# A change to a kernel

A Trainium2 kernel in raw Bass. Each change is traced through the code before it is run; then its result is given, and at the end why.

## The inputs

From the reference program:

~~~python
D_MODEL = 1024
BATCH = 1
SEQ = 256
DEPTH = 2
D_CONV_A = 512
CONV_A_WIDTH = 3
D_CONV_B = 512
CONV_B_WIDTH = 31
N_HEADS = 16
HEAD_DIM = 64
D_ATTN = N_HEADS * HEAD_DIM
BLOCK_Q = 128
N_GROUPS = 4
EXPERTS_PER_GROUP = 8
N_EXPERTS = N_GROUPS * EXPERTS_PER_GROUP
TOP_K = 2
D_EXPERT = 512
ROW_CHUNK = 256
LN_EPS = 1e-5
DEEPNORM_ALPHA = (2 * DEPTH) ** 0.25
DEEPNORM_BETA = (8 * DEPTH) ** -0.25
N_EVEN = (DEPTH + 1) // 2
N_ODD = DEPTH // 2
D_IN_EVEN = 3 * D_CONV_A + 2 * D_CONV_B
D_MIX_EVEN = D_CONV_A + D_CONV_B
RMS_EPS = 1e-6
ROPE_THETA = 500000.0
SSD_HEAD_DIM = 64
SSD_D_INNER = D_MODEL
SSD_HEADS = SSD_D_INNER // SSD_HEAD_DIM
SSD_GROUPS = 4
SSD_D_STATE = 128
SSD_CONV = 4
SSD_CHUNK = 256
SSD_CONV_DIM = SSD_D_INNER + 2 * SSD_GROUPS * SSD_D_STATE
DIL_PAIRS = ((128, 1), (512, 4), (2048, 16))
DIL_HEAD_DIM = 64
DIL_HEADS_PER_GROUP = 8
DIL_HEADS = DIL_HEADS_PER_GROUP * len(DIL_PAIRS)
DIL_QKV = DIL_HEADS * DIL_HEAD_DIM
MOBA_HEAD_DIM = 64
def setup_inputs(seed=0):
    out = dict(first_inputs(seed))
    for name, value in second_inputs(seed + 1).items():
        if name != "x":
            out[name + "_2"] = value
    return out
def setup_inputs(seed=0):
    import zlib
    import numpy as np
    out = dict(_drawn_inputs(seed))
    spreads = {}
    factors = {'even_conv_b_bias': 3.97,
     'even_norm_b_b': 7.411,
     'router_group_b': 8.0,
     'router_expert_b': 6.291,
     'even_conv_b_2': 6.188,
     'even_q_norm_2': 8.0,
     'even_k_norm_2': 8.0,
     'odd_norm_w_2': 5.751,
     'odd_q_norm_2': 8.0,
     'odd_k_norm_2': 8.0}
    for name, (base, spread) in spreads.items():
        noise = np.random.default_rng([zlib.crc32(name.encode()), seed]).standard_normal(out[name].shape)
        drawn = base * np.exp(spread * noise) if base else spread * noise
        out[name] = jnp.asarray(drawn.astype(out[name].dtype))
    for name, factor in factors.items():
        out[name] = (out[name] * factor).astype(out[name].dtype)
    return out
~~~

## The kernel

This version passes the check below. Parts that the changes do not touch are left out, as marked.

~~~python
from contextlib import ExitStack
import numpy as np
import concourse.bass as bass
from concourse import mybir
F32 = mybir.dt.float32
I32 = mybir.dt.int32
ALU = mybir.AluOpType
ACT = mybir.ActivationFunctionType
AX = mybir.AxisListType.X
P = 128
TOK = 256
D = 1024
KT = D // P
ALPHA = 4 ** 0.25
LN_EPS, RMS_EPS = 1e-5, 1e-6
# ... lines 16 to 42 left out
CONV, MOE0, STICK, MOE1, SSD, MOBA = range(6)
# ... lines 44 to 53 left out
CONST, CONST_WORDS = layout([
# ... lines 55 to 101 left out
def build(nc, a, out, first=0, last=5):
    on = range(first, last + 1)
# ... lines 104 to 114 left out
    with ctx:
# ... lines 116 to 118 left out
        def sem(name):
            if name not in sems:
                sems[name] = ctx.enter_context(nc.semaphore(name))
            return sems[name]
        ring = sb("ring", RING * SLOT_WORDS)
        con = sb("constants_sb", CONST_WORDS)
        par = sb("params_sb", PARAM_WORDS)
        x_w = sb("x_tok", 2 * D)
# ... lines 127 to 129 left out
        arena = sb("arena", ARENA)
        ps = ctx.enter_context(nc.psum_tensor("ps", [P, 8, 512], F32))
        def bank(b):
            return ps[:, b, :]
        def C(name):
            return con[:, CONST[name][0]:CONST[name][1]]
        def Q(name):
            return par[:, PARAM[name][0]:PARAM[name][1]]
# ... lines 138 to 145 left out
        ident, ones = C("ident"), C("ones")
# ... lines 147 to 152 left out
        slot4 = [ring[:, s * SLOT_WORDS:(s + 1) * SLOT_WORDS].rearrange("p (k n) -> p k n", k=4)
                 for s in range(RING)]
        sm = Region(whole=sb("small", 640), size=640)
# ... lines 156 to 161 stand in the diff
        gate = sm(2, "p (t n) -> p t n", t=2)
        g1h = sm(8, "p (t n) -> p t n", t=2)
        tie4 = sm(8, "p (t n) -> p t n", t=2)
        picked = sm(64, "p (t g j) -> p t g j", t=2, g=4)
        el = sm(16, "p (t n) -> p t n", t=2)
        tie8 = sm(16, "p (t n) -> p t n", t=2)
        top = sm(4, "p (n t o) -> p n t o", n=2, t=2)
        one_hot = sm(32, "p (n t j) -> p n t j", n=2, t=2)
        dexp = sm(2, "p (t n) -> p t n", t=2)
        w12 = sm(4, "p (n t o) -> p n t o", n=2, t=2)
        s8 = sm(16, "p (t n) -> p t n", t=2)
        w8 = sm(16, "p (t n) -> p t n", t=2)
        s32 = sm(64, "p (t n) -> p t n", t=2)
        wt32 = sm(64, "p (t n) -> p t n", t=2)
        rankm = sm(72, "p (t n) -> p t n", t=2)
        cnt_f = sm(1)
        ge_m = sm(8, "p (t n) -> p t n", t=2)
        gap, gidx = sm(2), sm(2)
# ... lines 180 to 194 left out
        def wait_x(eng, stage, tiles=(0, 1)):
            for t in tiles:
                if stage == first:
                    eng.wait_ge(x_in, 32)
                else:
                    eng.wait_ge(x_ready[t], stage - first)
# ... lines 201 to 205 left out
            def add(self, ins):
                ins.then_inc(self.sem, 1)
                self.n += 1
# ... lines 209 to 213 left out
            def run(self, ins):
                self.add(ins)
                self.settle()
# ... lines 217 to 258 left out
        dt_v = [ss_s[:, 32 * n:32 * n + 32].rearrange("p (t h) -> p t h", t=2) for n in range(8)]
# ... lines 260 to 279 left out
        at_h = at_qk
# ... lines 281 to 305 left out
        def _(sp):
            sp.dma_start(con[:, 0:P], a["constants"][:, 0:P]).then_inc(x_in, 16)
# ... lines 308 to 365 left out
            def small_loads():
                sp.dma_start(con[:, P:], a["constants"][:, P:]).then_inc(const_in, 16)
# ... lines 368 to 378 left out
            for t in range(2):
                sp.wait_ge(x_ready[t], len(on))
# ... lines 381 to 383 left out
        def _(pool):
            step = Steps(pool, "pool_step")
            def rotate(grp, gains):
                mul = ALU.mult
                for w in range(2):
# ... lines 389 to 407 left out
                    x1, x2 = qk[:, :, :, 0:8], qk[:, :, :, 8:16]
# ... lines 409 to 419 left out
            for n, stage in enumerate(on):
                if stage <= MOE1:
# ... lines 422 to 427 left out
                    for k, v in enumerate((a[f"ln_{kind}_g"], a[f"ln_{kind}_b"])):
                        pool.dma_start(lnr[:, k, :], v[stage // 2:stage // 2 + 1, :]
                                       .broadcast_to([P, D])).then_inc(ln_in, 16)
# ... lines 431 to 435 left out
                if stage == MOBA:
# ... lines 437 to 439 left out
        def _(pe):
            def transposes(name, src, ready=lambda t, kk: None, tiles=(0, 1)):
                for b in range(2 * tiles[0], 2 * tiles[-1] + 2):
                    t, kk = b // 2, b % 2
                    ready(t, kk)
                    for j in range(4):
                        k = 4 * kk + j
                        ins = pe.transpose(bank(b)[:, j * P:(j + 1) * P],
                                           src[:, t, k * P:(k + 1) * P], ident)
                    ins.then_inc(transposed, 1)
            def wait_T(name, n=4):
                pe.wait_ge(moved_T, 4 * turn[name] + n)
            def normed(stage):
                def ready(t, kk):
                    if kk == 0 and stage != first:
                        pe.wait_ge(sem("x_half"), 2 * (stage - first - 1) + t + 1)
                    elif stage != first or kk == 0:
                        wait_x(pe, stage, (t,))
                return ready
            def channels(g, b0):
                arrive(pe, g)
                w = slot8[slot(g)]
                for m in range(4):
                    o = ps[:, b0 + m // 2, (m % 2) * TOK:(m % 2 + 1) * TOK]
                    for k in range(KT):
                        ins = pe.matmul(o, w[:, k, m * P:(m + 1) * P], xT[:, k, :],
                                        start=(k == 0), stop=(k == KT - 1))
                ins.then_inc(chunk_done, 1)
            def tokens(g, b0):
                arrive(pe, g)
                w = slot8[slot(g)]
                for t in range(2):
                    for k in range(KT):
# ... lines 473 to 478 stand in the diff
                        pe.matmul(bank(2 * t + n), scale, x[:, t, n * 512:(n + 1) * 512],
                                  start=True, stop=False, skip_group_check=True)
            def output_tile(g0, n_chunks, mixT, scale, c, t, seeded=False, parts=(0, 1)):
                if c == 0 and scale is not None and not seeded:
                    residual(scale, (t,))
# ... lines 484 to 486 left out
                for n in parts:
                    for k in range(4):
                        ins = pe.matmul(bank(2 * t + n), mixT[:, 4 * c + k, t * P:(t + 1) * P],
                                        w[:, k, n * 512:(n + 1) * 512],
                                        start=(scale is None and c == 0 and k == 0),
                                        stop=(c == n_chunks - 1 and k == 3),
                                        skip_group_check=True)
# ... lines 494 to 497 left out
            def output(g0, n_chunks, mixT, scale, first_chunk=0, before=lambda c, t: None):
                for c in range(first_chunk, n_chunks):
                    for t in range(2):
                        before(c, t)
                        output_tile(g0, n_chunks, mixT, scale, c, t)
            def conv_mixers():
                g = base[CONV]
                transposes("x0", x, lambda t, kk: wait_x(pe, CONV, (t,)))
                wait_T("x0")
                channels(g, 4)
                channels(g + 1, 6)
                pe.wait_ge(const_in, 32)
                pe.wait_ge(sem("cv_sig"), 1)
                channels(g + 2, 4)
                pe.wait_ge(sem("cv_gated"), 1)
                channels(g + 3, 6)
                pe.wait_ge(sem("cv_a_out"), 1)
                channels(g + 4, 4)
# ... lines 516 to 540 left out
            def moe_round(tag, rnd, chunk, arrived, peeled, place):
                def s(name):
                    return sem(f"{tag}_{name}")
                def gather(half, ks=range(4)):
                    for k in ks:
                        for t in range(2):
                            kk = 4 * half + k
# ... lines 548 to 557 left out
                def quad(i, chunk_at):
# ... lines 559 to 563 left out
                    def up(e):
                        if e >= 2:
                            pe.wait_ge(s("hidden_turned"), i * QUAD + (n2 * QUAD + e - 1))
                        for half in range(2):
# ... lines 568 to 572 left out
                            for k in range(4):
                                for q in range(QUAD):
                                    ins = pe.matmul(
# ... lines 576 to 581 left out
                                        skip_group_check=True)
# ... lines 583 to 586 left out
                    def turn_hidden(e):
                        pe.wait_ge(s("hidden"), i * QUAD + (n2 * QUAD + e + 1))
                        pe.transpose(ps[:, 4 + e % 2, 0:P], hid[:, e % 2, :],
                                     ident).then_inc(s("turning"), 1)
# ... lines 591 to 607 left out
                    for k in range(4):
                        arrived(pe, i, 2 * QUAD + k)
                        w = chunk_at(2 * QUAD + k)
                        for part in (range(0, 2), range(2, 4)):
                            if part[0] and k == 3:
                                arrived(pe, i, TAIL)
                            for n in range(2):
                                for e in part:
                                    ins = pe.matmul(ps[e * SLOTS:(e + 1) * SLOTS, 6 + n, :],
# ... lines 617 to 619 left out
                                                    skip_group_check=True)
# ... lines 621 to 635 left out
            def experts(stage, layer):
                no, name = layer_no(stage), f"x{stage}"
# ... lines 638 to 644 left out
                def logits(t):
                    pe.wait_ge(sem("lgT_moved"), 2 * (no - 1) + t + 1)
# ... lines 647 to 660 left out
                for _ in range(FRONT_SPINS):
                    pe.matmul(ps[:, 7, 0:TOK], ident, con[:, 0:TOK], start=True, stop=True,
                              skip_group_check=True)
                pe.wait_ge(sem("chosen"), no)
                pe.matmul(ps[:, 5, 0:32], C("before"), s32[:, 0, :], start=True, stop=True)
                pe.matmul(ps[:, 5, 32:64], ones, s32[:, 0, :], start=True, stop=False)
                pe.matmul(ps[:, 5, 32:64], C("before"), s32[:, 1, :], start=False, stop=True)\
                    .then_inc(sem("ranked"), 1)
                pe.matmul(ps[:, 4, TOK:TOK + 32], ones, s32[:, 0, :], start=True, stop=False)
                pe.matmul(ps[:, 4, TOK:TOK + 32], ones, s32[:, 1, :], start=False, stop=True)\
# ... lines 671 to 692 left out
                with pe.If(n > SLOTS):
# ... lines 694 to 700 left out
                                                + i * (16 * QUAD_CHUNKS) + 16 * (j + RING))
                            moe_round(f"m{layer}_more", rnd, sem(f"m{layer}_more_chunk"), more,
                                      None, lambda j: slot4[j % RING])
# ... lines 704 to 710 stand in the diff
                        pe.wait_ge(sem("sk_taken"), 2 if c == 3 else c)
                        arrive(pe, g + c)
                    w = slot8[slot(g + c)]
# ... lines 714 to 725 left out
                def seed(t):
                    pe.wait_ge(sem("sk_taken"), 6 if t == 0 else 3)
                    for n in range(2):
                        pe.matmul(bank(STICK_OUT[t] + n), C("alpha"),
                                  x[:, t, n * 512:(n + 1) * 512], start=True, stop=False,
                                  skip_group_check=True)
                def out(t, k):
# ... lines 733 to 736 left out
                    for n in range(2):
                        ins = pe.matmul(bank(STICK_OUT[t] + n), sk_mixT[:, k, t * P:(t + 1) * P],
                                        w[:, k % 4, n * 512:(n + 1) * 512], start=False,
                                        stop=(k == KT - 1), skip_group_check=True)
# ... lines 741 to 754 left out
                def later(pr):
# ... lines 756 to 759 left out
                    pe.matmul(o, C("from_on"), m[:, :, 0:TOK], start=True, stop=False,
                              skip_group_check=True)
                    pe.matmul(o[:, :, P:], ones, m[:, :, TOK:], start=False, stop=True,
                              skip_group_check=True)
# ... lines 764 to 768 left out
                def mix(pr):
# ... lines 770 to 774 left out
                    for first_tile in (True, False):
                        for hh in range(2):
# ... lines 777 to 781 left out
                            else:
                                ins = pe.matmul(o[:, P:], sk_v[:, 1, h * 64:(h + 1) * 64],
                                                w[:, TOK:HEAD_COLS], start=False, stop=True,
                                                skip_group_check=True)
# ... lines 786 to 883 left out
            def attention(grp, ahead, extra=None):
# ... lines 885 to 907 left out
                def turn_p(pr):
# ... lines 909 to 912 left out
                    for hh in range(2):
                        for c in range(3):
                            ins = pe.transpose(ps[:, 4 + hh, c * P:(c + 1) * P],
                                               at_p[:, hh, c * P:(c + 1) * P], ident)
                    ins.then_inc(sem("at_turned"), 1)
                def mix(pr):
# ... lines 919 to 923 left out
                    for first_tile in (True, False):
                        for hh in range(2):
                            h, w = 2 * pr + hh, at_pT[:, hh, :]
                            o = ps[64 * hh:64 * hh + 64, b, c:c + TOK]
                            if first_tile:
                                pe.matmul(o, at_v[:, 0, h * 64:(h + 1) * 64], w[:, 0:TOK],
                                          start=True, stop=False, skip_group_check=True)
                            else:
                                ins = pe.matmul(o[:, P:], at_v[:, 1, h * 64:(h + 1) * 64],
                                                w[:, TOK:HEAD_COLS], start=False, stop=True,
                                                skip_group_check=True)
# ... lines 935 to 941 left out
                fill()
                mix(3)
# ... lines 944 to 960 stand in the diff
                pe.matmul(ps[:, 1, 0:16], C("upto"), av[:, 0, :], start=True, stop=True)
                pe.matmul(ps[:, 1, 16:32], ones, av[:, 0, :], start=True, stop=False)
                pe.matmul(ps[:, 1, 16:32], C("upto"), av[:, 1, :], start=False, stop=True)
                sums = con[:, CONST["upto"][0]:CONST["ones"][1]]
                pe.matmul(ps[0:16, 1, 64:64 + TOK], av[:, 0, :], sums, start=True, stop=False,
                          skip_group_check=True)
                pe.matmul(ps[0:16, 1, 64 + P:64 + TOK], av[:, 1, :], C("upto"), start=False,
                          stop=True, skip_group_check=True).then_inc(sem("ss_cs"), 1)
                def turn_x(u):
# ... lines 970 to 972 left out
                    for j in range(4):
                        ins = pe.transpose(bank(2 + u % 2)[:, j * P:(j + 1) * P],
                                           xa[:, 4 * (u % 2) + j, (u // 2) * P:(u // 2 + 1) * P],
                                           ident)
                    ins.then_inc(sem("ss_turned"), 1)
                pe.wait_ge(sem("ss_taken"), 8 * 3)
                channels(g + 4, 4)
                turn_x(0)
                turn_x(1)
                pe.wait_ge(sem("ss_taken"), 8 * 4)
                channels(g + 5, 6)
# ... lines 984 to 1003 left out
                def y(pr):
# ... lines 1005 to 1007 left out
                    for first_tile in (True, False):
                        for hh in range(2):
# ... lines 1010 to 1012 left out
                            if first_tile:
                                pe.matmul(o, ss_x[:, 0, c], m[:, 0:TOK], start=True, stop=False,
                                          skip_group_check=True)
# ... lines 1016 to 1019 left out
                def square_sums(pr):
                    pe.wait_ge(sem("ss_sq"), pr + 1)
                    q = pr // 2
                    pe.matmul(ps[:, 2 + q // 2, (q % 2) * TOK:(q % 2 + 1) * TOK], ones,
# ... lines 1024 to 1055 left out
                weights_T(2, 4)
                output_tile(g + 16, 3, mixT12, None, 1, 1, parts=(1,))
                pe.wait_ge(sem("at_mixT"), 1)
# ... lines 1059 to 1067 stand in the diff
                        half(kind, g + n, part, 4 + 2 * (n % 2))
                no = 1 if SSD in on else 0
                attention(g_no(3), [(kind, g + 4 + n) for n, kind in enumerate("qkv")])
                def first_weights():
                    pe.wait_ge(sem("at_weighed"), no + 1)
                    pe.wait_ge(sem("at_proj"), projected[0])
                    weights_T(0, 0)
                def early():
                    pe.wait_ge(sem("at_mixT"), no + 1)
                    output_tile(g + 8, 2, mixT12, None, 0, 0)
                attention(g_no(4), [("gate", g + 7)], [first_weights, early])
                pe.wait_ge(sem("at_weighed"), no + 2)
# ... lines 1080 to 1082 left out
                pe.wait_ge(sem("at_mixT"), no + 2)
                output(g + 8, 2, mixT12, None, 1)
            if first != CONV:
                pe.wait_ge(const_in, 32)
            run = {CONV: conv_mixers, MOE0: lambda: experts(MOE0, 0), STICK: stick_breaking,
                   MOE1: lambda: experts(MOE1, 1), SSD: ssd_dilated, MOBA: block_attention}
            for stage in on:
                run[stage]()
        @block.scalar
        def _(act):
# ... lines 1093 to 1098 left out
            def move_T(name, dst, scale=1.0, banks=None):
                for b in banks or ((0, 2) if name[0] == "q" else (0, 1)):
                    act.wait_ge(transposed, 4 * turn[name] + b + 1)
                    kk = b % 2
                    act.activation(dst[:, 4 * kk:4 * kk + 4, (b // 2) * P:(b // 2 + 1) * P],
                                   bank(b).rearrange("p (k c) -> p k c", k=4), ACT.Copy,
                                   scale=scale).then_inc(moved_T, 1)
            def done(g):
                act.wait_ge(chunk_done, g + 1)
            def root(n, at=0):
                roots[0] += 1
                act.wait_ge(sem("squares"), roots[0])
                y = root_w[:, TOK + at:TOK + at + n]
                step.run(act.activation(y, root_w[:, at:at + n], ACT.Ln))
                act.activation(y, y, ACT.Exp, scale=-0.5).then_inc(sem("roots"), 1)
            def two_banks(b):
                return ps[:, b:b + 2, :]
            def conv_mixers():
# ... lines 1117 to 1120 left out
                for m in range(4):
                    for k in range(DIAG_TAPS):
                        at = m * CONV_B + VECTOR_TAPS + k
                        act.activation(cv_diag[:, m, k, :], ident, ACT.Copy,
                                       scale=taps[:, at:at + 1]).then_inc(sem("cv_diag"), 1)
# ... lines 1126 to 1135 left out
                for m in range(4):
                    act.activation(cv_mixT[:, 4 + m, :], cv_g[:, m, :], ACT.Silu,
                                   bias=Q("norm_b")[:, m:m + 1], scale=Q("norm_g")[:, m:m + 1])\
# ... lines 1139 to 1143 left out
            def moe_round(tag, rnd, chunk, first_chunk):
                def s(name):
                    return sem(f"{tag}_{name}")
# ... lines 1147 to 1169 left out
            def experts(stage, layer):
# ... lines 1171 to 1181 left out
                act.activation(ge, ge_m, ACT.Exp).then_inc(sem("exp_out"), 1)
                act.wait_ge(sem("exp_arg"), 2 * layer_no(stage))
                act.activation(dexp[:, :, 0], gap, ACT.Exp).then_inc(sem("exp_out"), 1)
# ... lines 1185 to 1196 left out
            def stick_breaking():
# ... lines 1198 to 1212 left out
                def log_part(pr):
                    act.wait_ge(sem("sk_az"), pr + 1)
                    step.run(act.activation(sk_l[:, pr % 2], sk_l[:, pr % 2], ACT.Exp,
                                            scale=-1.0))
# ... lines 1217 to 1269 left out
            def attention(grp, out_g, ahead, between=lambda pr: None):
                move_T(qk_turn(grp), at_qkT, 0.125)
                def exps(pr):
# ... lines 1273 to 1276 left out
                    for hh in range(2):
                        for t in range(2):
                            h = 2 * pr + hh
                            c = slice(0, P) if t == 0 else slice(P, HEAD_COLS)
                            act.activation(at_p[:, hh, c], at_sm[:, hh, c], ACT.Exp,
                                           bias=at_nmx[:, t, h:h + 1],
# ... lines 1283 to 1310 left out
            def spread(grp):
                act.activation(at_wx[grp % 2].rearrange("p t (h d) -> p (t h) d", d=64),
                               at_wt[:, grp].rearrange("p t h -> p (t h)").unsqueeze(2)
                               .broadcast_to([P, 16, 64]), ACT.Copy).then_inc(sem("at_wx"), 1)
            def rms(stage):
                for t in range(2):
# ... lines 1317 to 1333 stand in the diff
                        k = 4 * c + m
                        if c >= 2 and m == 0:
                            act.wait_ge(sem("ss_conv"), 4 * (c - 1))
                        act.activation(ss_pad[:, c % 2, m, 3:3 + TOK], src, ACT.Copy)\
                            .then_inc(sem("ss_taken"), 1)
                        act.activation(xa[:, k, :], src, ACT.Identity, bias=b[:, k:k + 1],
                                       scale=w[:, k, 3:4]).then_inc(sem("ss_taken"), 1)
# ... lines 1341 to 1360 left out
                for n in range(SSD_HEADS // 2):
                    for h in (2 * n, 2 * n + 1):
                        act.wait_ge(sem("ss_arg"), 2 * (h + 1))
                        act.activation(ss_arg[:, h % 2, :], ss_arg[:, h % 2, :], ACT.Exp)\
# ... lines 1365 to 1387 left out
                act.activation(at_em, at_em, ACT.Exp).then_inc(sem("at_em_exp"), 1)
# ... lines 1389 to 1393 left out
            def block_attention():
# ... lines 1395 to 1405 left out
                no = 1 if SSD in on else 0
                def first_spread(pr):
                    if pr == 0:
                        act.wait_ge(sem("at_weighed"), no + 1)
                        spread(0)
                attention(n + 1, 1, [("gate6", g + 7)], first_spread)
                act.wait_ge(sem("at_weighed"), no + 2)
# ... lines 1413 to 1417 left out
            for stage in on:
                run[stage]()
        @block.vector
        def _(dve):
            step = Steps(dve, "dve_step")
# ... lines 1423 to 1426 left out
            def move_T(name, dst, banks=None, column=None):
                if banks is None:
                    banks = (1, 3) if name[0] == "q" else (2, 3)
                for b in banks:
                    kk = b % 2
                    dve.wait_ge(transposed, 4 * turn[name] + b + 1)
                    o = dst[:, 4 * kk:4 * kk + 4, (b // 2) * P:(b // 2 + 1) * P]
# ... lines 1434 to 1436 left out
                    else:
                        f = column[:, 4 * kk:4 * kk + 4].unsqueeze(2).broadcast_to([P, 4, P])
# ... lines 1439 to 1446 left out
            def root_begin(o, i, scale, eps, at=0):
                v, y, w = root_parts(o, at)
                dve.tensor_scalar(v, i, scale, eps, mul, add).then_inc(sem("squares"), 1)
                roots[0] += 1
                return roots[0]
            def root_end(o, n, at=0):
                v, y, w = root_parts(o, at)
                dve.wait_ge(sem("roots"), n)
                step.run(dve.tensor_tensor(w, v, y, mul))
                step.run(dve.tensor_tensor(w, w, y, mul))
                step.run(dve.tensor_scalar(w, w, -0.5, 1.5, mul, add))
# ... lines 1458 to 1464 stand in the diff
                def arrived(t):
                    if stage in (MOE0, MOE1):
                        dve.wait_ge(sem("m_scattered"), 2 * QUADS * layer_no(stage) - 1 + t)
                    elif t == 0:
                        dve.wait_ge(tile_out, out_no(stage))
                    else:
                        dve.wait_ge(chunk_done, base[stage] + STAGE_CHUNKS[stage])
                def statistics(t):
                    for n in range(2):
                        step.add(dve.bn_stats(stats[:, t, n, :], bank(at[t] + n)))
                    step.settle()
                    step.run(dve.bn_aggr(mv[:, t, :], stats[:, t].rearrange("p n s -> p (n s)")))
                    begun[t] = root_begin(rstd[:, t], mv[:, t, 1:2], 1.0, LN_EPS, t)
                def centred(t):
                    dve.wait_ge(ln_in, rows)
                    step.add(dve.scalar_tensor_tensor(
                        x[:, t].rearrange("p (n c) -> p n c", n=2), two_banks(at[t]),
                        mv[:, t, 0:1], lnr[:, 0, :].rearrange("p (n c) -> p n c", n=2),
# ... lines 1483 to 1488 stand in the diff
                                                       lnr[:, 1, n * 512:(n + 1) * 512], mul, add)
                        ins.then_inc(x_ready[t] if n else sem("x_half"), 1)
                arrived(0)
                statistics(0)
                centred(0)
                if stage in (MOE0, MOE1):
                    arrived(1)
                    statistics(1)
                    scaled(0)
                else:
                    scaled(0)
                    arrived(1)
                    statistics(1)
                centred(1)
                scaled(1)
            def taps(src, dst, w, n, which, bias=None):
                for k in which:
                    for m in range(4):
# ... lines 1507 to 1511 left out
                        elif bias is not None:
                            ins = dve.tensor_scalar(dst[:, m, :], src[:, m, 0:TOK],
                                                    w[:, m * n:m * n + 1], bias[:, m:m + 1],
# ... lines 1515 to 1574 left out
            def moe_round(tag, rnd, chunk, first_chunk, choose_first=True):
                def s(name):
                    return sem(f"{tag}_{name}")
# ... lines 1578 to 1603 left out
            def experts(stage, layer):
                no = layer_no(stage)
                dve.memset(rankm[:, :, 32:], 0.0).then_inc(sem("padded"), 1)
                move_T(f"x{stage}", xT, banks=(3,))
                dve.wait_ge(sem("padded"), no)
                dve.wait_ge(sem("logits"), no)
# ... lines 1610 to 1616 left out
                dve.wait_ge(sem("exp_arg"), 2 * no - 1)
# ... lines 1618 to 1630 left out
                def spread(o, i):
                    return dve.tensor_tensor(o.rearrange("p t (g j) -> p t g j", g=4),
                                             g1h.unsqueeze(3).broadcast_to(four),
                                             i.unsqueeze(2).broadcast_to(four), mul)
# ... lines 1635 to 1637 left out
                dve.wait_ge(sem("exp_out"), 2 * no - 1)
                gt = gate[:, :, 0]
                step.run(dve.tensor_reduce(gt, ge, AX, add))
                dve.wait_ge(sem("chosen"), no)
                dve.wait_ge(sem("ranked"), no)
# ... lines 1643 to 1645 left out
                pick_four(slice(0, QUAD)).then_inc(sem("m_picked"), 1)
                dve.wait_ge(sem("exp_out"), 2 * no)
# ... lines 1648 to 1651 left out
                step.run(dve.tensor_tensor(w8, one_hot[:, 0], w12[:, 0].broadcast_to([P, 2, 8]),
                                           mul))
                step.run(dve.tensor_tensor(tie8, one_hot[:, 1], w12[:, 1].broadcast_to([P, 2, 8]),
# ... lines 1655 to 1657 left out
                dve.wait_ge(sem("totalled"), no)
# ... lines 1659 to 1663 left out
                with dve.If(n > SLOTS):
# ... lines 1665 to 1667 left out
                    with dve.Fori(0, ROUNDS - 1) as rnd:
                        with dve.If(n - rnd * SLOTS > SLOTS):
                            dve.wait_ge(sem(f"m{layer}_more_lowered"), rnd + 1)
                            moe_round(f"m{layer}_more", rnd, sem(f"m{layer}_more_chunk"),
                                      rnd * (QUAD_CHUNKS * QUADS) + 1)
                            dve.wait_ge(sem(f"m{layer}_more_scattered"),
# ... lines 1674 to 1680 stand in the diff
                later_mask = C("stick_add").unsqueeze(1).broadcast_to([P, 2, HEAD_COLS])
                def masked(pr):
                    dve.wait_ge(sem("sk_scored"), pr + 1)
# ... lines 1684 to 1716 left out
                for n in range(SB_PAIRS):
                    if n + 1 < SB_PAIRS:
                        masked(n + 1)
                    logs(n)
                    if n + 1 < SB_PAIRS:
# ... lines 1722 to 1732 stand in the diff
                dve.wait_ge(sem("at_sq"), 2 * grp + w + 1)
                if grp:
                    dve.wait_ge(sem("at_qk"), 2 * (grp - 1) + w + 1)
# ... lines 1736 to 1738 left out
                dve.tensor_scalar(head_v[:, w], head_w[:, w], 1.0 / 64, RMS_EPS, mul, add)\
                    .then_inc(sem("head_v"), 1)
            def attention(grp, out_g, mask, qk_ahead, between=lambda pr: None,
                          last=lambda: None):
                move_T(qk_turn(grp), at_qkT)
                def masked(pr):
# ... lines 1745 to 1748 left out
                    dve.tensor_tensor(at_sm, ps[:, 2:4, 0:HEAD_COLS],
                                      mask.unsqueeze(1).broadcast_to([P, 2, HEAD_COLS]), add)\
                        .then_inc(sem("at_masked"), 1)
                    dve.wait_ge(sem("at_masked"), n + 1)
                    hs = slice(2 * pr, 2 * pr + 2)
# ... lines 1754 to 1785 left out
                if qk_ahead:
                    mean_squares(grp + 1, "k")
                last()
# ... lines 1789 to 1812 stand in the diff
                        for j in range(2):
                            step.run(dve.scalar_tensor_tensor(
# ... lines 1815 to 1826 left out
                for u in range(4):
                    t, hs = u // 2, slice(8 * (u % 2), 8 * (u % 2) + 8)
                    dve.wait_ge(sem("ss_turned"), u + 1)
                    dve.tensor_tensor(
# ... lines 1831 to 1833 left out
                        d[6][:, t, hs].unsqueeze(2).broadcast_to(hd), mul).then_inc(sem("ss_x"), 1)
# ... lines 1835 to 1877 left out
                def between(pr):
# ... lines 1879 to 1885 left out
                    else:
                        for m in range(8):
                            q = m // 2
                            step.add(dve.scalar_tensor_tensor(
                                xa[:, m, :], xa[:, m, :], Q("ssd_norm")[:, m:m + 1],
# ... lines 1891 to 1901 left out
                dve.tensor_tensor(em3, mx3, lm.unsqueeze(1).broadcast_to([P, 3, 16]), sub)\
# ... lines 1903 to 1907 left out
                dve.tensor_tensor(wt3, em3, ls.unsqueeze(1).broadcast_to([P, 3, 16]), mul)\
# ... lines 1909 to 1916 left out
                    if q:
                        step.run(dve.tensor_tensor(at_oT[:, 0], at_oT[:, 0], at_oT[:, q], add))
# ... lines 1919 to 1926 stand in the diff
                    else:
# ... lines 1928 to 1937 stand in the diff
                mean_squares(n, "q")
                mean_squares(n, "k")
# ... lines 1940 to 1942 left out
                def mixed(grp):
                    o = at_oT[:, grp].rearrange("p (b k) t -> p b (k t)", b=2)
                    wT = (3 if two else 0) + grp + 1
# ... lines 1946 to 1949 left out
                    dve.wait_ge(sem("at_proj"), (10 if two else 0) + 4 * (grp + 1))
# ... lines 1951 to 1957 left out
                finish(MOBA)
            if first != CONV:
                dve.wait_ge(const_in, 32)
            run = {CONV: conv_mixers, MOE0: lambda: experts(MOE0, 0), STICK: stick_breaking,
                   MOE1: lambda: experts(MOE1, 1), SSD: ssd_dilated, MOBA: block_attention}
            if first != CONV:
                wait_x(dve, first)
            for stage in on:
# ... lines 1966 to 2033 left out
~~~

## The check

Each version is built for the chip and then run in the instruction-level simulator with its race detector on. The run must end, and the outputs must be finite and agree with the reference within bounds. A version can fail by a data race, a semaphore race, a deadlock, NaN or inf, wrong values, a read of memory that it has not written, or a refusal by the build. The simulator fills memory that was never written with NaN and refuses most reads of bytes that still belong to an earlier tile. The race detector takes semaphore waits and drains, with what follows from them, as order. Queue order serves between TensorE's matmuls and transposes, except in the row-tile case below; on another engine it does not order a compute instruction's write after an earlier compute instruction's read, whatever the distance. It also counts as data races, when nothing orders them, two engines on one PSUM bank and 32-partition quadrant, reads included; two matmuls from different row tiles of one tiling mode into one bank and quadrant; and two Pool instructions in which different Q7 cores both read or both write the same 16 partitions, the cores being counted from each operand's start partition. A wait on an engine's compute instruction covers its earlier compute instructions. Most reads of SBUF or PSUM bytes last written under another tensor's name are refused, padding included.

## Change 1, to the kernel above

~~~diff
--- before.py
+++ after.py
@@ -156,6 +156,7 @@
         stats = sm(24, "p (t n s) -> p t n s", t=2, n=2)
         mv = sm(4, "p (t s) -> p t s", t=2)
         rstd = sm(2, "p (t s) -> p t s", t=2)
+        rms_r = sm(2, "p (t s) -> p t s", t=2)
         lg = sm(72, "p (t n) -> p t n", t=2)
         gm = sm(2, "p (t n) -> p t n", t=2)
         ge = sm(8, "p (t n) -> p t n", t=2)
@@ -473,6 +474,10 @@
                         ins = pe.matmul(bank(b0 + t), xT[:, k, t * P:(t + 1) * P], w[:, k, :],
                                         start=(k == 0), stop=(k == KT - 1))
                 ins.then_inc(chunk_done, 1)
+            def keep_warm(n):
+                for _ in range(n):
+                    pe.matmul(ps[:, 5, 0:TOK], ident, con[:, 0:TOK], start=True, stop=True,
+                              skip_group_check=True)
             def residual(scale, tiles=(0, 1)):
                 for t in tiles:
                     for n in range(2):
@@ -704,7 +709,11 @@
                     pe.sem_inc(sem(f"m{layer}_more_over"), 1)
             def stick_breaking():
                 g = base[STICK]
-                transposes("x2", x, normed(STICK))
+                if MOE0 in on:
+                    keep_warm(8)
+                transposes("x2", x, normed(STICK), (0,))
+                keep_warm(2)
+                transposes("x2", x, normed(STICK), (1,))
                 wait_T("x2")
                 def quarter(c, q):
                     if q == 0:
@@ -944,17 +953,23 @@
                 fill()
             def ssd_dilated():
                 g = base[SSD]
-                transposes("h4", at_h, lambda t, kk: pe.wait_ge(sem(f"h_ready{t}"), 1))
+                def ready(t, kk):
+                    pe.wait_ge(sem(f"h_ready{t}"), kk + 1)
+                if MOE1 in on:
+                    keep_warm(17)
+                transposes("h4", at_h, ready, (0,))
+                transposes("h4", at_h, ready, (1,))
                 wait_T("h4")
+                channels(g, 4)
+                channels(g + 1, 6)
                 dw = Q("dt_w").rearrange("p (k n) -> p k n", k=KT)
                 for t in range(2):
                     for k in range(KT):
                         ins = pe.matmul(ps[:, 0, t * 16:(t + 1) * 16], xT[:, k, t * P:(t + 1) * P],
                                         dw[:, k, :], start=(k == 0), stop=(k == KT - 1))
                 ins.then_inc(sem("ss_dt"), 1)
-                for c in range(4):
-                    if c >= 2:
-                        pe.wait_ge(sem("ss_taken"), 8 * (c - 1))
+                for c in (2, 3):
+                    pe.wait_ge(sem("ss_taken"), 8 * (c - 1))
                     channels(g + c, 4 + 2 * (c % 2))
                 pe.wait_ge(sem("ss_a"), 1)
                 av = dt_v[5]
@@ -1059,9 +1074,12 @@
                 output(g + 16, 3, mixT12, None, 2)
             def block_attention():
                 g = base[MOBA]
-                transposes("h5", at_h,
-                           lambda t, kk: pe.wait_ge(sem(f"h_ready{t}"),
-                                                    2 if first <= SSD else 1))
+                def ready(t, kk):
+                    pe.wait_ge(sem(f"h_ready{t}"), (2 if SSD in on else 0) + kk + 1)
+                transposes("h5", at_h, ready, (0,))
+                if SSD in on:
+                    keep_warm(7)
+                transposes("h5", at_h, ready, (1,))
                 wait_T("h5")
                 for n, kind in enumerate(("q", "k", "v", "gate")):
                     for part in range(2):
@@ -1317,17 +1335,20 @@
                     wait_x(act, stage, (t,))
                     act.activation(junk[:, t, :], x[:, t, :], ACT.Square,
                                    accum_out=mv[:, t, 0:1]).then_inc(sem("h_sq"), 1)
-                root(2)
+                    root(1, 2 + t)
             def ssd_dilated():
                 g = base[SSD]
                 rms(SSD)
-                act.wait_ge(sem("ss_dabs"), 1)
-                step.run(act.activation(dt_v[2], dt_v[1], ACT.Exp, scale=-1.0))
-                act.activation(dt_v[3], dt_v[2], ACT.Ln, bias=ones[:, 0:1])\
-                    .then_inc(sem("ss_soft"), 1)
-                act.activation(dt_v[4][:, 0, :], Q("a_log"), ACT.Exp).then_inc(sem("ss_soft"), 1)
+                def soft_dt():
+                    act.wait_ge(sem("ss_dabs"), 1)
+                    step.run(act.activation(dt_v[2], dt_v[1], ACT.Exp, scale=-1.0))
+                    act.activation(dt_v[3], dt_v[2], ACT.Ln, bias=ones[:, 0:1])\
+                        .then_inc(sem("ss_soft"), 1)
+                    act.activation(dt_v[4][:, 0, :], Q("a_log"), ACT.Exp).then_inc(sem("ss_soft"), 1)
                 w, b = Q("conv2_w").rearrange("p (m k) -> p m k", k=4), Q("conv2_b")
                 for c in range(4):
+                    if c == 2:
+                        soft_dt()
                     done(g + c)
                     for m in range(4):
                         src = ps[:, 4 + 2 * (c % 2) + m // 2, (m % 2) * TOK:(m % 2 + 1) * TOK]
@@ -1458,7 +1479,7 @@
                 step.run(dve.tensor_tensor(o, y, w, mul))
             def inv_root(o, i, scale, eps):
                 root_end(o, root_begin(o, i, scale, eps))
-            def layer_norm(stage):
+            def layer_norm(stage, before_last=lambda: None):
                 rows = 32 * (stage - first + 1)
                 begun = {}
                 at = STICK_OUT if stage == STICK else (0, 2)
@@ -1483,6 +1504,8 @@
                         sub, mul))
                 def scaled(t):
                     root_end(rstd[:, t], begun[t], t)
+                    if t:
+                        before_last()
                     for n in range(2):
                         part = x[:, t, n * 512:(n + 1) * 512]
                         ins = dve.scalar_tensor_tensor(part, part, rstd[:, t, 0:1],
@@ -1674,7 +1697,10 @@
                                         rnd * (2 * QUADS) + 2 * QUADS)
                             dve.tensor_scalar(rankm, rankm, -float(SLOTS), None, add)\
                                 .then_inc(sem(f"m{layer}_more_lowered"), 1)
-                layer_norm(stage)
+                if stage == MOE1 and SSD in on:
+                    layer_norm(stage, lambda: rms_begin(1, 0))
+                else:
+                    layer_norm(stage)
             def stick_breaking():
                 g = base[STICK]
                 move_T("x2", xT)
@@ -1722,11 +1748,15 @@
                         magnitude(n + 1)
                         soft(n + 1)
                 layer_norm(STICK)
-            def rms_norm(no):
-                dve.wait_ge(sem("h_sq"), 2 * no)
-                inv_root(rstd[:, :, 0], mv[:, :, 0], 1.0 / D, RMS_EPS)
-                for t in range(2):
-                    dve.tensor_scalar(at_h[:, t], x[:, t], rstd[:, t, 0:1], None, mul)\
+            rms_begun = {}
+            def rms_begin(no, t):
+                dve.wait_ge(sem("h_sq"), 2 * (no - 1) + t + 1)
+                rms_begun[no, t] = root_begin(rms_r[:, t], mv[:, t, 0:1], 1.0 / D, RMS_EPS, 2 + t)
+            def rms_norm(no, t):
+                root_end(rms_r[:, t], rms_begun[no, t], 2 + t)
+                for n in range(2):
+                    c = slice(n * 512, (n + 1) * 512)
+                    dve.tensor_scalar(at_h[:, t, c], x[:, t, c], rms_r[:, t, 0:1], None, mul)\
                         .then_inc(sem(f"h_ready{t}"), 1)
             def mean_squares(grp, kind):
                 w = int(kind == "k")
@@ -1789,24 +1819,31 @@
                 move_o(1)
             def ssd_dilated():
                 g = base[SSD]
-                rms_norm(1)
+                if MOE1 not in on:
+                    rms_begin(1, 0)
+                rms_norm(1, 0)
+                rms_begin(1, 1)
+                rms_norm(1, 1)
                 move_T("h4", xT, range(4), Q("norm4"))
                 pad0 = ss_pad[:, :, :, 0:3].rearrange("p b m t -> p (b m) t")
-                step.add(dve.memset(pad0, 0.0))
+                step.run(dve.memset(pad0, 0.0))
                 d = dt_v
-                dve.wait_ge(sem("ss_dt"), 1)
-                step.run(dve.tensor_tensor(
-                    d[0], ps[:, 0, 0:32].rearrange("p (t h) -> p t h", t=2),
-                    Q("dt_b").unsqueeze(1).broadcast_to([P, 2, 16]), add))
-                dve.scalar_tensor_tensor(d[1], d[0], -1.0, d[0], mul, ALU.max)\
-                    .then_inc(sem("ss_dabs"), 1)
-                dve.wait_ge(sem("ss_soft"), 2)
-                step.run(dve.scalar_tensor_tensor(d[6], d[0], 0.0, d[3], ALU.max, add))
-                dve.scalar_tensor_tensor(d[5], d[6], -1.0,
-                                         d[4][:, 0:1, :].broadcast_to([P, 2, 16]), mul, mul)\
-                    .then_inc(sem("ss_a"), 1)
+                def steps():
+                    dve.wait_ge(sem("ss_dt"), 1)
+                    step.run(dve.tensor_tensor(
+                        d[0], ps[:, 0, 0:32].rearrange("p (t h) -> p t h", t=2),
+                        Q("dt_b").unsqueeze(1).broadcast_to([P, 2, 16]), add))
+                    dve.scalar_tensor_tensor(d[1], d[0], -1.0, d[0], mul, ALU.max)\
+                        .then_inc(sem("ss_dabs"), 1)
+                    dve.wait_ge(sem("ss_soft"), 2)
+                    step.run(dve.scalar_tensor_tensor(d[6], d[0], 0.0, d[3], ALU.max, add))
+                    dve.scalar_tensor_tensor(d[5], d[6], -1.0,
+                                             d[4][:, 0:1, :].broadcast_to([P, 2, 16]), mul, mul)\
+                        .then_inc(sem("ss_a"), 1)
                 w = Q("conv2_w")
                 for c in range(4):
+                    if c == 2:
+                        steps()
                     for m in range(4):
                         k = 4 * c + m
                         dve.wait_ge(sem("ss_taken"), 2 * k + 2)
@@ -1919,8 +1956,11 @@
                 dve.wait_ge(sem("at_proj"), 10)
                 dve.tensor_tensor(mixT12[:, 8:12, :], at_oT[:, 0], at_g4, mul)\
                     .then_inc(sem("at_mixT"), 1)
-                finish(SSD)
-            def finish(stage):
+                def normed(t):
+                    rms_begin(2, t)
+                    rms_norm(2, t)
+                finish(SSD, normed if MOBA in on else lambda t: None)
+            def finish(stage, after=lambda t: None):
                 for t in range(2):
                     if t == 0:
                         dve.wait_ge(tile_out, out_no(stage))
@@ -1928,10 +1968,14 @@
                         dve.wait_ge(chunk_done, base[stage] + STAGE_CHUNKS[stage])
                     xt = x[:, t].rearrange("p (n c) -> p n c", n=2)
                     dve.tensor_tensor(xt, two_banks(2 * t), xt, add).then_inc(x_ready[t], 1)
+                    after(t)
             def block_attention():
                 g = base[MOBA]
                 two = SSD in on
-                rms_norm(2 if two else 1)
+                if not two:
+                    for t in range(2):
+                        rms_begin(1, t)
+                        rms_norm(1, t)
                 move_T("h5", xT, range(4), Q("norm5"))
                 causal = C("att_add")[:, 3 * HEAD_COLS:]
                 n, no = g_no(3), (1 if two else 0)
~~~

### Trace

1. Hunks in order.
 - `rms_r = sm(2, ...)`: two more words in the `small` region, which shifts later fields.
 - PE `keep_warm(n)`: fp32 matmuls from `ident` and `con[:, 0:TOK]` into bank 5.
 - STICK: 8 and 2 spins; `transposes` split by tile.
 - SSD PE: `h_ready{t}` thresholds kk+1, 17 spins, channels g and g+1 moved before the dt matmul (bank 0).
 - MOBA PE: thresholds 2+kk+1, 7 spins between tiles.
 - ACT `rms`: `root(1, 2 + t)` per tile; `soft_dt` moved to c == 2.
 - DVE `layer_norm`: hook `before_last`, used by MOE1 for `rms_begin(1, 0)`.
 - DVE `rms_begin`/`rms_norm`: per tile; `at_h` written in halves.
 - DVE SSD: memset settled, `steps()` at c == 2.
 - `finish`: hook running norm 2 per tile; MOBA begins its own norm only if SSD is off.

2. Space in `small`. The printed fields, the new one included, add up to 24+4+2+2+72+2+8+2+8+8+64+16+16+4+32+2+4+16+16+64+64+72+1+8+4 = 515 words of 640. Lines 180-194 may take more from it and are left out; growth is 2 words. `rms_r[:, t]` is [P, 1], the same shape as `rstd[:, t]`, which `root_begin` already takes. It is first written by the last `step.run(dve.tensor_tensor(o, y, w, mul))` of `root_end` and read after it. No unwritten read.

3. Do the spins meet a reader of bank 5? They are start and stop matmuls in one full row tile, so TensorE order serves between them and other matmuls. In the MoE, bank 5 holds `ps[:, 4 + e % 2, 0:P]` of `turn_hidden`. The copies out feed the down matmuls into banks 6 and 7, whose waits are in lines 591-607, left out; the data flow needs those copies done. The earlier rank sums in bank 5 feed `rankm`, then the gather. Scattered results sit in banks 0 to 3, as `at = (0, 2)` shows, so the DVE layer norm reads no bank 5. `con` is covered: `const_in` 32 is waited for when first != CONV, and inside `conv_mixers` otherwise.

4. Spins in MOBA run after `transposes("h5", at_h, ready, (0,))`, which waits for `h_ready0` 3 and 4. Those increments follow `finish(SSD)` for tile 0, after all DVE attention reads. ACT's earlier reads of bank 5 come before its last `at_proj` increment, which DVE waits for ahead of the `at_mixT` that PE waits for. Spins in STICK at first == STICK touch an unused bank. The next writers of bank 5 are PE itself, and their consumers wait for later PE increments. This closes.

5. Transpose counts. With tiles (0,), b runs over 0, 1; with (1,), over 2, 3. `transposed` rises four times in the old order, so `4 * turn[name] + b + 1` still matches. For SSD, `h_ready0` gets 1 after columns 0:512 and 2 after 512:1024; kk = 0 reads k 0..3, kk = 1 reads k 4..7. In MOBA after SSD the values are 3 and 4; without SSD they are 1 and 2. Both agree.

6. Banks under early transposes. In MOBA, PE writes banks 0 and 1 while DVE may read banks 2 and 3 in `two_banks(2 * t)` for t = 1. Writing banks 2 and 3 waits for `h_ready1` 3, after that read. In SSD, `h_ready0` 1 follows both `centred` calls. No shared bank.

7. Can the root handshake deadlock? MOE1 on DVE: begin t0, begin t1, end t0, x_ready[0], end t1, then `rms_begin(1, 0)` waits `h_sq` >= 1. ACT in `rms(SSD)` waits only x_ready[0], squares tile 0 and increments, then `root(1, 2)` waits on `squares`. DVE supplies it, writes tile 1, raises x_ready[1], then `rms_norm(1, 0)` waits for the root. ACT goes on to tile 1, `h_sq` 2, `root(1, 3)`; DVE does begin(1,1) and norm(1,1). Orders agree on both sides. Norm 2: `h_sq` 3 follows x_ready[0] from `finish`, and 4 follows x_ready[1]; each is raised before `after(t)`. With SSD or MOBA first, begin comes first and pairs likewise.

8. Data of the roots. ACT overwrites `mv[:, 0, 0:1]` after x_ready[0], later than `centred(0)`'s read; `mv[:, 1, 0:1]` after x_ready[1], later than `centred(1)`. Columns 2 and 3 of `root_w` differ from the layer norm's 0 and 1. Their reuse follows waits on `roots` and settled steps. The read of `x[:, t]` for `at_h` follows an `h_sq` wait, which follows `x_ready[t]`, so DVE's own write of x is covered.

9. New overlap: DVE writes `at_h[:, 0]` while ACT may write `junk[:, 1]`; before, `h_sq` 2 kept them apart. Do they share bytes? `at_h = at_qk` is printed, but the place of `junk` is left out. Equal tile layouts would stay disjoint, separate regions too; no printed line shows a clash. In `finish`, `at_h[:, 0]` is also written while PE works on tile 1's output from `mixT12`; `mixT12` is filled while `at_qk` serves attention, so they coexist already.

10. SSD loop. PE: g into banks 4-5, g+1 into 6-7, dt into bank 0 (`wait_T` says bank 0 has been moved), then c = 2 waits `ss_taken` 8, c = 3 waits 16. ACT: c = 0, 1 give 16 increments with no dt wait; at c = 2 it waits `ss_dabs`. DVE: c = 0, 1 need up to `ss_taken` 16, then `steps()` waits `ss_dt`, raises `ss_dabs`, waits `ss_soft` 2. ACT then waits `ss_conv` 4, already given by DVE at c = 0. PE waits `ss_a` after c = 3. No cycle.

11. What did the moved dt block cover? The taps read `pad0`, written by the memset; it is now `step.run`, so settled. ACT's writes of `ss_pad` and `xa` lost the `ss_dabs` wait, but `done(g)` follows `wait_T("h4")`, hence the DVE moves and the reads of `at_h`. Bank 0 is read by DVE while PE writes 4 to 7; PE's later work follows `ss_a`.

12. Weighing. Counts, halves, root order and loop order agree on every printed line. The riskiest new access is `at_h[:, 0]` beside ACT's `junk[:, 1]`; tile-wise indexing closes it if they share a base, while the placement itself is unseen. Next is the spin in bank 5 after the MoE, closed by the hidden-turn dependency before the down matmuls. The forecast is a pass, with a data race as the residual risk.

Verdict before the run: it passes the check (chance of passing: 82 in 100).

### Result

The version passed the check. It also gave the right result on a Trainium2 chip.

## Why change 1 passed

A near version failed with a data race:

~~~text
RaceCondition: Single-core race (core 0)
READ(arena) without proper synchronization with prior op WRITE(arena) which is DVE instruction #485, but this READ is only synchronized with DVE instructions through #484.
Prior Instruction I-7118 : DVE Memset out=[dt.float32@arena_set+6144:[[15800, 128], [259, 8], [1, 3]]] mode=Const constant=0  update:S[dve_step]++1
[cut]
~~~

From that version to this one:

~~~diff
--- before.py
+++ after.py
@@ -1827,5 +1827,5 @@
                 move_T("h4", xT, range(4), Q("norm4"))
                 pad0 = ss_pad[:, :, :, 0:3].rearrange("p b m t -> p (b m) t")
-                step.add(dve.memset(pad0, 0.0))
+                step.run(dve.memset(pad0, 0.0))
                 d = dt_v
                 def steps():
~~~

The easiest place to break was the zero padding of `ss_pad`. Before the change, `step.add(dve.memset(pad0, 0.0))` was followed by the `step.run` calls of the dt work, ahead of the `for c in range(4)` loop. `run` is `self.add(ins)` then `self.settle()`, and those calls also settled the memset. The change moves that work into `steps()`, called at c == 2, so the first tap of c == 0 would run with no settle between the memset and it; the taps' own `step.run` settles only afterwards. `step.run(dve.memset(pad0, 0.0))` restores it.

The near version kept `step.add`. Its message names the DVE memset, whose pattern [259, 8], [1, 3] is eight rows of 3 + 256 words with three zeroed. That is `pad0`. The reader is cut from the message. It is likely the first tap: its `ss_taken` wait leads through `done(g)` and PE's `wait_T("h4")` back to DVE's `move_T`, just before the memset. That fits "only synchronized with DVE instructions through #484" against memset #485. The tap's `step.run(dve.scalar_tensor_tensor(` is printed right after the `ss_taken` wait, but its operands are left out.

The deciding rule is in the check and the message: a wait or drain must order the write before the read. The Trainium skill's page on VectorE likewise says the per-op DRAIN does not make a same-engine read after write safe. The near version on a chip: not run.

The trace in hindsight. Step 11 decided it: it asked what the moved dt block covered, and closed the taps' read of `pad0` with "it is now `step.run`, so settled". The near version's message confirms that line.

The 515 words of step 2 and the `ss_taken` values 8 and 16 of step 10 recount correctly.

Step 12 ranked `at_h[:, 0]` beside `junk[:, 1]` as riskiest and did not list the memset. Step 9 rested on the unprinted place of `junk`, step 3 on left-out MoE waits, and step 11 on left-out tap lines. The clean run settles the doubts of steps 3 and 9 for the simulator's detector. The right result on the chip shows no fault there, but does not prove each of these orders.

To carry over. When a block that settles a step counter is moved later, list every earlier unsettled write on that engine, such as a memset made with `step.add`, and check that a settle, another wait or a drain orders each before the first read that now comes ahead of the block.
